# A change to a kernel

A Trainium2 kernel in raw Bass. Each change is traced through the code before it is run; then its result is given, and at the end why.

## The inputs

From the reference program:

~~~python
D_MODEL = 1024
BATCH = 1
SEQ = 128
DEPTH = 2
DEC_BATCH = 1
DEC_SEQ = 1024
PAST_LEN = 128
GRID_W = 64
N_MIXERS = 2
N_DIFF_LAYERS = (DEPTH + 1) // 2
N_GQA_LAYERS = DEPTH // 2
DIFF_HEADS = 8
DIFF_HEAD_DIM = 64
DIFF_WIDTH = DIFF_HEADS * 2 * DIFF_HEAD_DIM
GQA_HEADS = 16
GQA_KV_HEADS = 4
GQA_GROUP = GQA_HEADS // GQA_KV_HEADS
GQA_HEAD_DIM = 64
GQA_Q_WIDTH = GQA_HEADS * GQA_HEAD_DIM
GQA_KV_WIDTH = GQA_KV_HEADS * GQA_HEAD_DIM
ROPE_DIM = 64
ROPE_THETA = 10000.0
D_FF = 2816
CONV_WIDTH = 3
Q_BLOCK = 128
NORM_EPS = 1e-6
N_MOD = 6
kernel_name = "hybrid_diffattn_gqa_convffn_dit_step"
_drawn_inputs = setup_inputs
def setup_inputs(seed: int = 0) -> dict:
    key = jax.random.key(seed)
    ks = jax.random.split(key, 25)
    nrm = lambda k, shape: jax.random.normal(k, shape, jnp.float32)
    dh2 = 2 * DIFF_HEAD_DIM
    return {
        "x_prompt": nrm(ks[0], (BATCH, SEQ, D_MODEL)),
        "x_sample": nrm(ks[1], (DEC_BATCH, DEC_SEQ, D_MODEL)),
        "cache_k_diff": nrm(ks[2], (DEC_BATCH, N_DIFF_LAYERS, DIFF_HEADS, PAST_LEN, dh2)),
        "cache_v_diff": nrm(ks[3], (DEC_BATCH, N_DIFF_LAYERS, DIFF_HEADS, PAST_LEN, dh2)),
        "cache_k_gqa": nrm(ks[4], (DEC_BATCH, N_GQA_LAYERS, GQA_KV_HEADS, PAST_LEN, GQA_HEAD_DIM)),
        "cache_v_gqa": nrm(ks[5], (DEC_BATCH, N_GQA_LAYERS, GQA_KV_HEADS, PAST_LEN, GQA_HEAD_DIM)),
        "c": nrm(ks[6], (DEC_BATCH, D_MODEL)),
        "c_ctx": nrm(ks[7], (D_MODEL,)),
        "mod_w": nrm(ks[8], (DEPTH, D_MODEL, N_MOD * D_MODEL)) * D_MODEL ** -0.5,
        "mod_b": nrm(ks[9], (DEPTH, N_MOD * D_MODEL)) * 0.02,
        "norm_attn": 1.0 + 0.05 * nrm(ks[10], (DEPTH, D_MODEL)),
        "norm_ffn": 1.0 + 0.05 * nrm(ks[11], (DEPTH, D_MODEL)),
        "w_qkv_diff": nrm(ks[12], (N_DIFF_LAYERS, D_MODEL, 3 * DIFF_WIDTH)) * D_MODEL ** -0.5,
        "w_o_diff": nrm(ks[13], (N_DIFF_LAYERS, DIFF_WIDTH, D_MODEL)) * DIFF_WIDTH ** -0.5,
        "lambda_diff": 0.1 * nrm(ks[14], (N_DIFF_LAYERS, 4, DIFF_HEAD_DIM)),
        "subln_diff": 1.0 + 0.05 * nrm(ks[15], (N_DIFF_LAYERS, dh2)),
        "w_qkv_gqa": nrm(ks[16], (N_GQA_LAYERS, D_MODEL, GQA_Q_WIDTH + 2 * GQA_KV_WIDTH)) * D_MODEL ** -0.5,
        "w_o_gqa": nrm(ks[17], (N_GQA_LAYERS, GQA_Q_WIDTH, D_MODEL)) * GQA_Q_WIDTH ** -0.5,
        "q_norm_gqa": 1.0 + 0.05 * nrm(ks[18], (N_GQA_LAYERS, GQA_HEAD_DIM)),
        "k_norm_gqa": 1.0 + 0.05 * nrm(ks[19], (N_GQA_LAYERS, GQA_HEAD_DIM)),
        "w_up": nrm(ks[20], (DEPTH, D_MODEL, 2 * D_FF)) * D_MODEL ** -0.5,
        "conv_w": nrm(ks[21], (DEPTH, CONV_WIDTH, 2 * D_FF)) * CONV_WIDTH ** -0.5,
        "conv_b": nrm(ks[22], (DEPTH, 2 * D_FF)) * 0.02,
        "w_down": nrm(ks[23], (DEPTH, D_FF, D_MODEL)) * D_FF ** -0.5,
        "final_norm": 1.0 + 0.05 * nrm(ks[24], (D_MODEL,)),
    }
def setup_inputs(seed=0):
    import zlib
    import numpy as np
    out = dict(_drawn_inputs(seed))
    spreads = {}
    factors = {'cache_k_gqa': 5.487, 'cache_v_gqa': 5.064, 'q_norm_gqa': 8.0, 'conv_b': 3.801}
    for name, (base, spread) in spreads.items():
        noise = np.random.default_rng([zlib.crc32(name.encode()), seed]).standard_normal(out[name].shape)
        drawn = base * np.exp(spread * noise) if base else spread * noise
        out[name] = __import__('jax').numpy.asarray(drawn.astype(out[name].dtype))
    for name, factor in factors.items():
        out[name] = (out[name] * factor).astype(out[name].dtype)
    return out
~~~

## The kernel

This version passes the check below. Parts that the changes do not touch are left out, as marked.

~~~python
from collections import namedtuple
from contextlib import ExitStack
import numpy as np
import concourse.bass as bass
from concourse import mybir
F32 = mybir.dt.float32
F32R = mybir.dt.float32r
ALU = mybir.AluOpType
ACT = mybir.ActivationFunctionType
AX = mybir.AxisListType
P = 128
D = 1024
KC = D // P
NS = 1024
NP = 128
T = NS + NP
TT = T // P
NB = 384
NN = T // NB
# ... lines 20 to 22 left out
HEADS = 8
DH = 64
SCALE = DH ** -0.5
KW = PAST + NS + NP
QT = NS // P
# ... lines 28 to 45 left out
class Turns:
    def __init__(self, uses, own):
        self.order, self.place, self.prior = {}, {}, {}
        count, turns = {}, 0
        for use in uses:
# ... lines 51 to 54 left out
            place, turns = "AB"[turns % 2], turns + 1
            self.place[use], self.prior[use] = place, count.get(place, 0)
            count[place] = count.get(place, 0) + 1
    def bank(self, use):
        return {"A": WORK, "B": WORK + 1}[self.place[use]]
    def done(self, use):
        return self.order[use] + 1
# ... lines 62 to 64 left out
    def wait_read(self, eng, free, use):
        eng.wait_ge(free[self.place[use]], self.prior[use] + 1)
# ... lines 67 to 83 left out
        g.PS = ctx.enter_context(nc.psum_tensor("psum", [P, 8, 512], F32))
        g.ident = sb("ident", [P, P])
        g.ones_d = sb("ones_d", [P, 1])
        g.ones_v = sb("ones_v", [P, 1])
        g.ones_h = sb("ones_h", [P, 2])
        g.half = sb("half", [P, 4])
# ... lines 90 to 100 left out
        g.one = sb("one", [P, 1])
# ... lines 102 to 139 left out
def linear_bank(g, pe, bank, wh, wl, n, half=None):
    ks = range(KC) if half is None else range(half * KC // 2, (half + 1) * KC // 2)
    for k in ks:
        last = product(pe, g.PS[:, bank, 0:NB], wh[:, k, :], wl[:, k, :], g.Hh[:, k, n * NB:(n + 1) * NB],
                       g.Hl[:, k, n * NB:(n + 1) * NB], k == ks[0], k == ks[-1])
    return last
OUT_DMAS = (1, 4)
def load_out_weights(g, eng, layer, m, sem):
# ... lines 148 to 150 left out
    rows = g.a.w_o_gqa[0].rearrange("(p u i d) n -> u d p i n", p=2, u=2, i=4)
    for u in range(2):
        for p in range(2):
            eng.dma_start(g.wr[u * DH:(u + 1) * DH, m % 2, 4 * p:4 * p + 4, :],
                          rows[u, :, p, :, m * P:(m + 1) * P]).then_inc(sem, 16)
# ... lines 156 to 158 left out
def next_out_weights(g, sp, b, layer):
    sp.wait_ge(b.wo_lo, 1)
    load_out_weights(g, sp, layer, 2, b.wo_in0)
    sp.wait_ge(b.wo_lo, 2)
    load_out_weights(g, sp, layer, 3, b.wo_in1)
def out_weights_in(sp, b, layer):
    sp.wait_ge(b.wo_in0, 2 * 16 * OUT_DMAS[layer])
    sp.wait_ge(b.wo_in1, 2 * 16 * OUT_DMAS[layer])
def first_out_weights_hi(g, act, b, layer, m):
    act.wait_ge((b.wo_in0, b.wo_in1)[m], 16 * OUT_DMAS[layer])
    act.activation(g.wh[:, m, :, :], g.wr[:, m, :, :], ACT.Copy).then_inc(b.wo_hi, 1)
def first_out_weights_lo(g, pool, b, m):
# ... lines 171 to 199 stand in the diff
        pool.wait_ge(b.y_split, pieces + start + 2)
        for save, part in ((g.oh_save, hi), (g.ol_save, lo)):
            pool.dma_start(save[bass.ds(h, 1), :, cols].rearrange("o p t -> (o p) t"), part.bitcast(F32)).then_inc(b.y_out, 16)
def add_gated(g, dve, m, n, bank, gate):
    for lo, hi, cond in ((n * NB, min((n + 1) * NB, NS), 0), (max(n * NB, NS), (n + 1) * NB, 1)):
        if lo < hi:
            last = dve.scalar_tensor_tensor(g.x[:, m, lo:hi], g.PS[:, bank, lo - n * NB:hi - n * NB],
# ... lines 207 to 220 left out
class Norm:
    def __init__(self, g, b, index, which, order, stat_banks, full=None):
        self.g, self.b, self.index, self.which, self.order = g, b, index, which, order
# ... lines 224 to 230 left out
        self.full = full
# ... lines 232 to 242 left out
    def add(self, pool, e):
# ... lines 244 to 247 left out
        done = sums_before(self.order, e)
# ... lines 249 to 262 left out
    def root(self, pool, n):
        pool.wait_ge(self.b.ms_d, self.n0 + n + 1)
        pool.tensor_tensor(self.b.r[:, n, :], self.b.ms[:, n, :], self.g.half[:, 0:3], ALU.pow).then_inc(self.b.r_d, 1)
# ... lines 266 to 274 left out
        for lo, hi, cond in token_parts(n):
# ... lines 276 to 284 left out
        for lo, hi, cond in token_parts(n):
# ... lines 286 to 294 left out
        for lo, hi, cond in token_parts(n):
# ... lines 296 to 308 left out
        last = dve.tensor_tensor(
            g.mod[:, 16 * s:16 * s + 16, cond].rearrange("p (j k) -> p j k", j=4),
            src.rearrange("p (k j c) -> p c j k", k=4, j=4)[:, cond],
            g.par[:, PC_MB + 16 * s:PC_MB + 16 * s + 16].rearrange("p (j k) -> p j k", j=4), ALU.add)
# ... lines 313 to 318 left out
        last = dve.scalar_tensor_tensor(g.coef[:, i, :, cond], g.mod[:, sc:sc + KC, cond], 1.0, g.par[:, w:w + KC], ALU.add, ALU.mult)
    return last
def phase_input(g):
    nc, a, PS = g.nc, g.a, g.PS
# ... lines 323 to 334 left out
    with stack, nc.Block() as block:
# ... lines 336 to 394 left out
        def _(pool):
# ... lines 396 to 412 left out
            for t in range(3, TT):
                pool.wait_ge(b.x_t, 2 * (t - 2))
                pool.wait_ge(b.x_sq, t - 2)
                src = a.x_sample[0, t * P:(t + 1) * P, :] if t < QT else a.x_prompt[0, :, :]
# ... lines 417 to 505 left out
def phase_trunk(g, layer):
    nc, PS = g.nc, g.PS
# ... lines 508 to 521 left out
    LAST = GROUPS - 1
    END_COLS = [(0, NB), (NB, 2 * NB), (2 * NB, PADT)]
# ... lines 524 to 531 left out
    with stack, nc.Block() as block:
        @block.sync
        def _(sp):
# ... lines 535 to 559 left out
            if nx:
# ... lines 561 to 563 left out
                for n in range(NN):
                    sp.wait_ge(b.dn_add, DN * (GROUPS - 1) + KC * (n + 1))
                    cols = slice(n * NB, (n + 1) * NB)
# ... lines 567 to 727 left out
        def _(pe):
# ... lines 729 to 740 left out
            def up(i, j, first, last):
# ... lines 742 to 744 left out
                for n in range(NN):
                    bank = linear_bank(g, pe, 3 * (j % 2) + n, g.wh[:, j % 2], g.wl[:, j % 2], n)
# ... lines 747 to 816 left out
        def _(dve):
# ... lines 818 to 829 left out
            def mult(i, j):
# ... lines 831 to 890 left out
            def end_conv(n, step):
# ... lines 892 to 894 left out
                lo, hi = END_COLS[n]
# ... lines 896 to 902 left out
            def end_mult(n):
                lo, hi = END_COLS[n]
# ... lines 905 to 934 left out
def phase_final(g):
    nc, a, PS = g.nc, g.a, g.PS
# ... lines 937 to 939 left out
    y_out = [b.y_out0, b.y_out1]
# ... lines 941 to 990 left out
        for half in range(2):
# ... lines 992 to 1012 left out
def keys(t):
    return NKEY if t < QT else P
TILES = QT + 1
# ... lines 1016 to 1018 left out
PAIRS = [(0, 2), (2, 2), (4, 2), (6, 2), (8, 1)]
def transposes(g, pe, out, row, c0, n):
    for c in range(n):
        last = pe.transpose(out[:, c * P:(c + 1) * P], row[:, (c0 + c) * P:(c0 + c + 1) * P], g.ident[:, :])
    return last
def value_chunk(t0, c):
    return c if t0 < QT else KW // P - 1
def phase_diff_attention(g):
    nc, a, PS = g.nc, g.a, g.PS
    w = chunks(a.w_qkv_diff[0])
    b, stack = scope(g, "da", {
        "cos": ([P, NS], F32), "sin": ([P, NS], F32),
        "q": ([P, T], F32), "k": ([P, KW], F32), "vt": ([P, T], F32),
# ... lines 1032 to 1043 stand in the diff
    PIECE = {at: m for m, at in enumerate(SLOTS[:SLICES * KC])}
    ROUNDS = HEADS * TILES
    LAST = HEADS - 1
    def slice_uses(h, s):
        m = SLOTS.index((h, s)) if (h, s) in SLOTS else None
        if m is None or m > SLICES * KC:
            return []
        return [("MT", m // KC - 1)] * (m > 0 and m % KC == 0) + [("M", m)] * (m < SLICES * KC)
# ... lines 1052 to 1055 left out
    Y0 = 3
    def at(r):
        return (r // TILES, r % TILES)
    def project_use(r):
        h, s = at(r)
        return ("W", h + 1) + PROJ[s] if h < LAST else None
# ... lines 1062 to 1071 stand in the diff
        return [("BC",) + u[1:] for u in (weighted(r - 2) if r >= 2 else [])]
    def in_front(r):
        uses, tile = [], turned_tile(r)
        if tile:
            uses.append(("T",) + tile + (0,))
        uses += means(r) + spreads(r)
        if r < ROUNDS and at(r)[0] < LAST:
            uses += {2: [("ck", at(r)[0] + 1)], 3: [("ko", at(r)[0] + 1)]}.get(at(r)[1], [])
        return uses
    def behind(r):
        uses, tile = [], turned_tile(r)
        if tile and tile[1] < QT:
            uses.append(("T",) + tile + (1,))
            if rider(r) is None:
                uses.append(("T",) + tile + (2,))
# ... lines 1087 to 1096 stand in the diff
    def blocks_of(use):
        t, i = use[2:]
        return (0, 1) if t == QT else ((0, 4), (4, 4), (8, 1))[i]
# ... lines 1100 to 1121 stand in the diff
        eng.dma_start(b.mw[:, :, :].rearrange("p j n -> p (j n)"), rows[:, 0:1024]).then_inc(b.mw_in, 16)
        eng.dma_start(g.wr[:, 1, :, :].rearrange("p k n -> p (k n)"), rows[:, 1024:2048]).then_inc(b.mw_in, 16)
    def unit(h, x):
        return 3 * h + UNIT[x]
    def slot(h, x):
        return unit(h, x) % 2
    def transposed(eng, r):
# ... lines 1129 to 1131 left out
        else:
            eng.wait_ge(b.full, ring.done(("T",) + tile + (0 if tile[1] == QT else 2,)))
    with stack, nc.Block() as block:
        @block.sync
        def _(sp):
            def load_w(h, x):
                if unit(h, x) > 2:
                    sp.wait_ge(b.w_lo, unit(h, x) - 2)
                col = COL[x] + h
                sp.dma_start(g.wr[:, 0, :, :], w[:, :, col * P:(col + 1) * P]).then_inc(b.w_in, 16)
            def one(ap, h):
                return ap[0, 0, h]
            def cached_keys(h):
                if h:
                    sp.wait_ge(b.ko_out, 16 * h)
                sp.dma_start(b.ck[:, :], one(a.cache_k_diff, h)).then_inc(b.ck_in, 16)
# ... lines 1148 to 1150 left out
            def projected(h, x):
                if h == 0:
                    sp.wait_ge(b.ahead, len(AHEAD))
# ... lines 1154 to 1171 left out
            for h in range(HEADS):
                if h < LAST:
                    cached_keys(h + 1)
                else:
                    sp.wait_ge(b.w_lo, 3 * HEADS - 2)
                    sp.wait_ge(b.full, ring.done(("W", LAST, "v", 2)))
# ... lines 1178 to 1184 stand in the diff
                    load_w(h + 1, "v")
                for i in range(NN):
                    ring.wait_read(sp, free, ("vt", h, i))
                sp.dma_start(one(a.new_v_diff, h), b.v[:, KW // P - 1, :]).then_inc(b.v_out, 16)
# ... lines 1189 to 1191 left out
                new_keys(h + 1)
                if h + 2 < HEADS:
                    load_w(h + 2, "k")
# ... lines 1195 to 1201 stand in the diff
            out_weights_in(sp, b, 0)
            sp.wait_ge(b.ko_out, 16 * HEADS)
            sp.wait_ge(b.v_out, 16 * HEADS + 16)
        @block.scalar
        def _(act):
            def w_hi(h, x):
                act.wait_ge(b.w_in, 16 * (unit(h, x) - 1))
                act.activation(g.wh[:, slot(h, x), :, :], g.wr[:, 0, :, :], ACT.Copy).then_inc(b.w_hi, 1)
            def projected(use, src, sem, tile=None):
                h, x, n = use[1:]
# ... lines 1212 to 1219 stand in the diff
                act.wait_ge(b.full, ring.done(use))
                if x == "k" and n == 0:
# ... lines 1222 to 1231 stand in the diff
                    act.wait_ge(b.v_out, 16 * h + 16)
                act.wait_ge(b.full, ring.done(use))
                act.activation(b.v[:, 1 + 3 * i:4 + 3 * i, :], PS[:, ring.bank(use), 0:NB].rearrange("p (c q) -> p c q", c=3), ACT.Copy)\
                    .then_inc(free[ring.place[use]], 1)
            def keys_out(use):
                if use[0] == "ko":
                    if use[1]:
                        act.wait_ge(b.ck_in, 16 * use[1] + 16)
# ... lines 1240 to 1243 left out
                act.activation(dst, spot(use), ACT.Copy).then_inc(b.ck_d, 1)
            def softmax(r):
                t = at(r)[1]
                if r >= 2:
                    transposed(act, r - 2)
                for m in range(2):
                    e = b.e0[:, r % 2, :] if m == 0 else b.e1[:, :]
                    act.wait_ge(b.nmax, 2 * r + m + 1)
# ... lines 1252 to 1273 stand in the diff
                    if use[0] in ("ck", "ko"):
# ... lines 1275 to 1281 stand in the diff
            load_slice(act, 0, 0)
            for (x, n), bank in AHEAD.items():
                projected(("W", 0, x, n), PS[:, bank, :], b.ahead)
# ... lines 1285 to 1305 left out
            round_out(ROUNDS)
            round_out(ROUNDS + 1)
        @block.gpsimd
        def _(pool):
            def w_lo(h, x):
# ... lines 1311 to 1323 stand in the diff
            pool.dma_start(b.sin[:, :], a.rope_sin).then_inc(b.y_out, 16)
            w_lo(0, "v")
            w_lo(1, "k")
# ... lines 1327 to 1347 stand in the diff
                h, x, n = use[1:]
                bank = ring.bank(use)
                if n == 0:
                    pe.wait_ge(b.w_lo, unit(h, x) - 1)
                ring.wait_free(pe, free, use)
                if tile is not None:
                    transposes(g, pe, PS[:, bank, NB:NB + P], b.e0[:, (TILES * tile[0] + tile[1]) % 2, :], 8, 1).then_inc(b.turned, 1)
                linear_bank(g, pe, bank, g.wh[:, slot(h, x)], g.wl[:, slot(h, x)], n).then_inc(b.full, 1)
            def mod_piece(use):
                m, bank = use[1], ring.bank(use)
# ... lines 1358 to 1362 left out
            def mod_rows(use):
                ring.wait_read(pe, free, ("M", KC * use[1] + KC - 1))
                ring.wait_free(pe, free, use)
                transposes(g, pe, PS[:, ring.bank(use), :], b.acc[:, :], 0, 4).then_inc(b.full, 1)
            def tile_transposes(use):
                h, t = use[1:3]
                c0, n = blocks_of(use)
                if use[3] == 0:
                    pe.wait_ge(b.prob, TILES * h + t + 1)
                ring.wait_free(pe, free, use)
                transposes(g, pe, PS[:, ring.bank(use), :], b.e0[:, (TILES * h + t) % 2, :], c0, n).then_inc(b.full, 1)
            def value_rows(use):
                ring.wait_read(pe, free, ("W", use[1], "v", 2))
                ring.wait_free(pe, free, use)
                transposes(g, pe, PS[:, ring.bank(use), :], b.vt[:, :], 3 * use[2], 3).then_inc(b.full, 1)
            def key_rows(use):
                h = use[1]
                if use[0] == "ck":
                    pe.wait_ge(b.ck_in, 16 * h + 16)
                    src = b.ck[:, :]
                else:
                    ring.wait_read(pe, free, ("W", h, "k", 2))
# ... lines 1385 to 1418 stand in the diff
                elif use[0] == "PV":
                    weighted_values(use, r)
                else:
                    {"M": mod_piece, "MT": mod_rows, "T": tile_transposes, "vt": value_rows, "ck": key_rows, "ko": key_rows,
                     "ST": mean_square, "BC": spread}[use[0]](use)
# ... lines 1424 to 1426 left out
            def scores(r):
# ... lines 1428 to 1431 left out
                pe.wait_ge(b.ck_d, 2 * (h + 1 + (h < LAST and t > 3)) - (h < LAST and t == 3))
                for n, key, width in spans:
                    for x, (q, k) in enumerate(((b.nqh, b.nkh), (b.nql, b.nkh), (b.nqh, b.nkl))):
                        for m in range(2):
                            rows = slice(m * DH, (m + 1) * DH)
# ... lines 1437 to 1442 left out
            pe.wait_ge(b.ahead, len(AHEAD))
            for r in range(ROUNDS):
# ... lines 1445 to 1452 left out
                for use in behind(r):
                    do(use, r)
            pe.wait_ge(b.exp, 2 * ROUNDS)
# ... lines 1456 to 1470 stand in the diff
                n = 2 * ROPE_STEPS * h + (ROPE_STEPS if x == "q" else 0) + steps[0]
                link = Chain(dve, b.rope, n)
                for step in steps:
# ... lines 1474 to 1482 left out
            dve.wait_ge(b.y_out, 16)
            dve.tensor_scalar(b.wsub[:, :], g.par[:, PC_SUB:PC_SUB + 1], 1.0 - LAMBDA_INIT, None, ALU.mult).then_inc(b.sub, 1)
            dve.wait_ge(b.sub, 1)
            def maximum(r, m):
                t = at(r)[1]
                dve.wait_ge(b.s_mm, 2 * r + m + 1)
                dve.reduce_max(b.nb[:, m:m + 1], banks(g, m, t), AX.XY if t < QT else AX.X, negate=True).then_inc(b.nmax, 1)
            def combine(r):
                t = at(r)[1]
                link = Chain(dve, b.soft, 3 * r)
                e0, e1 = b.e0[:, r % 2, 0:keys(t)], b.e1[:, 0:keys(t)]
                dve.wait_ge(b.exp, 2 * r + 2)
                link(dve.reciprocal(b.rl[:, :], b.l[:, 1:2]))
                link(dve.scalar_tensor_tensor(b.c2[:, :], b.l[:, 0:1], b.rl[:, :], g.lam[:, 0:1], ALU.mult, ALU.mult))
# ... lines 1497 to 1519 stand in the diff
                src = PS[:, ring.bank(use), :]
                if use[0] == "MT":
                    done = add_mod_bias(g, dve, use[1] + 1, src)
                elif use[1] % KC == 0:
                    done = dve.tensor_copy(b.acc[:, :], src)
# ... lines 1525 to 1527 left out
                done.then_inc(free[ring.place[use]], 1)
            dve.wait_ge(b.ck_d, 2)
            rope(0, "k", range(ROPE_STEPS))
            rope(0, "q", range(ROPE_STEPS))
            for r in range(ROUNDS):
# ... lines 1533 to 1539 left out
                if h < LAST and s in K_ROPE:
                    if s == min(K_ROPE):
                        dve.wait_ge(b.ck_d, 2 * h + 4)
                    rope(h + 1, "k", K_ROPE[s])
                if h < LAST and s in Q_ROPE:
                    rope(h + 1, "q", Q_ROPE[s])
# ... lines 1546 to 1556 stand in the diff
    for m in range(2):
        last = pe.matmul(out[m * DH:(m + 1) * DH, :], r[:, m:m + 1].to_broadcast([P, DH]), g.ident[:, :], start=True, stop=True)
# ... lines 1559 to 1568 left out
PAIR_AT = {2: 0, 4: 1, 6: 2, 8: 3, 9: 4}
def gqa_filler(j, s):
    uses = [("PV", j, PAIR_AT[s])] if s in PAIR_AT else []
# ... lines 1572 to 1584 left out
def gqa_in_front(j, s):
    uses = gqa_transposes(j, s)
# ... lines 1587 to 1597 left out
class Places:
    def __init__(self, uses):
        self.index, self.prior, self.place, count = {}, {}, {}, {}
        for i, (use, place) in enumerate(uses):
# ... lines 1602 to 1604 left out
    def done(self, use):
        return self.index[use] + 1
# ... lines 1607 to 1609 left out
    def wait_read(self, eng, free, use):
        eng.wait_ge(free[self.place[use]], self.prior[use] + 1)
    def number(self, use):
        return {"F": WORK, "C": WORK + 1}.get(self.place[use], self.place[use])
    def bank(self, g, use):
        return g.PS[:, self.number(use), :]
    def rows(self, g, use, n):
        return g.PS[:, self.number(use), 0:n * P].rearrange("p (c q) -> p c q", c=n)
def phase_gqa_attention(g):
    nc, a, PS = g.nc, g.a, g.PS
# ... lines 1620 to 1628 left out
    free = {"F": b.free0, "C": b.free1, 0: b.free2, 1: b.free3, 2: b.free4}
    w_in = [b.w_in0, b.w_in1]
    BC0 = 2 * P
    early = b.pt[:, :, :, :].rearrange("p m c q -> p (m c q)")
    k = [early[:, p * KW:(p + 1) * KW] for p in range(2)]
    vt = [early[:, 2 * KW:2 * KW + T], early[:, 0:T]]
    ko = early[:, 2 * KW + T:2 * KW + T + 2 * P].rearrange("p (u t) -> p u t", u=2)
    ck = early[:, 2 * KW + T + 2 * P:2 * KW + T + 4 * P].rearrange("p (u t) -> p u t", u=2)
    ksq, krot = b.e[:, 0, :], b.e[:, 1, 0:NS]
    rk = b.y[:, 0, 0:4 * TT].rearrange("p (u t m) -> p u t m", u=2, t=TT)
    UNITS = [("K", 0), ("Q", 0), ("K", 1), ("V", 0), ("V", 1)] + [("Q", j) for j in range(1, HEADS)]
    unit = {x: i for i, x in enumerate(UNITS)}
# ... lines 1641 to 1645 left out
    ring = Places([(u, "FC"[i % 2]) for i, u in enumerate(FIRST)]
                  + [(u, gqa_place(u)) for j in range(HEADS) for s in range(STEPS) for u in gqa_transposes(j, s) + gqa_filler(j, s)])
    SIDE = {u: i + 1 for i, u in enumerate(["ck", "KS0", "KB0", "QS0", "KS1", "ko0", "KB1", "ko1"])}
    ROPE_END = {("K", 0): 5, ("Q", 0): 10, ("K", 1): 15}
    ROPE_END.update({("Q", j): 15 + 5 * j for j in range(1, HEADS)})
# ... lines 1651 to 1656 stand in the diff
        return x + ((NN - 1, 1) if x[0] == "Q" and x[1] else (NN - 1,))
    def loaded(x):
        same = [u for u in UNITS[2:unit[x] + 1] if unit[u] % 2 == unit[x] % 2]
        return 16 * sum(2 if u[0] == "Q" else 1 for u in same)
    with stack, nc.Block() as block:
        @block.sync
        def _(sp):
# ... lines 1664 to 1673 left out
            def swap_queries(j):
                if j == 0:
                    sp.wait_ge(b.ahead, len(AHEAD))
# ... lines 1677 to 1727 left out
        def _(act):
# ... lines 1729 to 1733 left out
            def copy_out(use, dst, cols, parts=1):
                act.wait_ge(b.full, ring.done(use))
                src = ring.bank(g, use)[:, 0:cols]
# ... lines 1737 to 1743 left out
            def keys_out(p, n):
                cols = slice(n * NB, (n + 1) * NB)
                src, sem = source(("K", p, n))
# ... lines 1747 to 1756 left out
            def queries_out(j, n):
                cols = slice(n * NB, (n + 1) * NB)
                src, sem = source(("Q", j, n))
# ... lines 1760 to 1763 left out
            def queries_half_out(j, n, half):
                cols = slice(n * NB, (n + 1) * NB)
                if half == 0:
                    src, sem = source(("Q", j, n, 0))
# ... lines 1768 to 1831 left out
            for j in range(HEADS):
                for s in range(STEPS):
# ... lines 1834 to 1838 left out
                    for use in gqa_transposes(j, s):
                        if use not in gqa_on_vector(j, s):
                            m, t, (c0, n) = use[3], use[2], groups_of(use[2])[use[4]]
                            act.wait_ge(b.full, ring.done(use))
                            act.activation(b.pt[:, m, c0:c0 + n, (t % 2) * P:(t % 2 + 1) * P], ring.rows(g, use, n), ACT.Copy)\
                                .then_inc(free[ring.place[use]], 1)
# ... lines 1845 to 1854 left out
        def _(pool):
# ... lines 1856 to 1860 left out
            def root(x):
                if x in (("K", 0), ("Q", 0), ("K", 1)):
                    pool.wait_ge(b.ms_d, MEAN[x])
                else:
                    ring.wait_read(pool, free, ("QS", x[1]))
                pool.tensor_tensor(root_of(x), root_of(x), g.half[:, 0:1].to_broadcast([P, 2 * TT]), ALU.pow).then_inc(b.r_d, 1)
# ... lines 1867 to 1873 stand in the diff
            w_lo(("V", 0))
            root(("Q", 0))
            w_lo(("V", 1))
            root(("K", 1))
# ... lines 1878 to 1890 left out
            pool.wait_ge(b.y_split, 2 * len(PAIRS) * HEADS)
        @block.tensor
        def _(pe):
            def project(x, n, half=None):
# ... lines 1895 to 1898 left out
                linear_bank(g, pe, ring.number(use), g.wh[:, i % 2], g.wl[:, i % 2], n, half).then_inc(b.full, 1)
# ... lines 1900 to 1942 left out
            def tile_transposes(use):
# ... lines 1944 to 1947 left out
                c0, n = groups_of(t)[i]
# ... lines 1949 to 1952 left out
            def weighted_values(j, p):
# ... lines 1954 to 1961 left out
                t, nk = t0 + n - 1, keys(t0) // P
# ... lines 1963 to 1998 left out
            pe.wait_ge(b.ck_d, 2)
# ... lines 2000 to 2005 left out
            for j in range(HEADS):
                for s in range(STEPS):
# ... lines 2008 to 2010 left out
                    if 0 < s < TILES:
                        scores(j, s)
                    if s == TILES and j + 1 < HEADS:
                        scores(j + 1, 0)
                    for use in gqa_transposes(j, s)[len(front):]:
                        tile_transposes(use)
# ... lines 2017 to 2023 stand in the diff
                        elif use[0] == "QS":
                            ring.wait_free(pe, free, use)
                            mean_squares(ring.bank(g, use)[:, 0:2 * TT], b.sq, 3 * NN + NN * use[1]).then_inc(b.full, 1)
# ... lines 2027 to 2033 stand in the diff
            def guard(x, src):
                c = MEAN[x]
                if c > 1:
                    dve.wait_ge(b.r_d, c - 1)
                return dve.tensor_scalar(root_of(x), src, EPS, None, ALU.add)
# ... lines 2039 to 2048 left out
            def key_guard(p):
                dve.wait_ge(b.side, SIDE[f"KS{p}"])
                guard(("K", p), PS[:, 0, 0:2 * TT]).then_inc(b.ms_d, 1)
            def normal_keys(p):
                dve.wait_ge(b.side, SIDE[f"KB{p}"])
                for n in range(NN):
                    s = slice(PAST + n * NB, PAST + (n + 1) * NB)
                    dve.scalar_tensor_tensor(k[p][:, s], k[p][:, s], g.par[:, PC_KN:PC_KN + 1], PS[:, 1 + n, 0:NB], ALU.mult,
                                             ALU.mult).then_inc(b.normed, 1)
# ... lines 2058 to 2066 left out
            def sums(j, p):
                t0, n = PAIRS[p]
# ... lines 2069 to 2090 left out
            for j in range(HEADS):
                for s in range(STEPS):
                    uses = gqa_on_vector(j, s)
# ... lines 2094 to 2140 left out
~~~

## The check

Each version is built for the chip and then run in the instruction-level simulator with its race detector on. The run must end, and the outputs must be finite and agree with the reference within bounds. A version can fail by a data race, a semaphore race, a deadlock, NaN or inf, wrong values, a read of memory that it has not written, or a refusal by the build. The simulator fills memory that was never written with NaN and refuses most reads of bytes that still belong to an earlier tile.

## Change 1, to the kernel above

~~~diff
--- before.py
+++ after.py
@@ -171,29 +171,26 @@
     pool.wait_ge(b.wo_hi, m + 1)
     pool.tensor_tensor(g.wl[:, m, :, :], g.wr[:, m, :, :], g.wh[:, m, :, :].bitcast(F32), ALU.subtract).then_inc(b.wo_lo, 1)
 OUT_LOADS = 16 * 2 * (HEADS - 1)
-def out_bank_ahead(g, pe, b, e, start):
+def out_bank_ahead(g, pe, b, e, split):
     m, n = WO_AHEAD[e]
     if n == 0:
         pe.wait_ge(b.wo_lo, m + 1)
     if e == 0:
         pe.wait_ge(b.o_in, OUT_LOADS)
-    pe.wait_ge(b.y_split, 2 * (len(PAIRS) * (HEADS - 1) + 2 + n) + start)
+    pe.wait_ge(b.y_split, split[n])
     return linear_bank(g, pe, WO_BANK[e], g.wh[:, m], g.wl[:, m], n)
 def load_outputs(g, sp, b):
     for k in range(HEADS - 1):
         sp.dma_start(g.Hh[:, k, :].bitcast(F32), g.oh_save[k]).then_inc(b.o_in, 16)
         sp.dma_start(g.Hl[:, k, :].bitcast(F32), g.ol_save[k]).then_inc(b.o_in, 16)
-def store_output(g, pool, b, h, p, last, y, start):
-    t0, n = PAIRS[p]
-    pieces = 2 * (len(PAIRS) * h + p)
-    cols = slice(t0 * P, (t0 + n) * P)
-    y = y[:, 0:n * P]
+def store_output(g, pool, b, h, unit, cols, y, last, start):
+    pieces, n = 2 * unit, cols.stop - cols.start
     if last:
         hi, lo = g.Hh[:, HEADS - 1, cols], g.Hl[:, HEADS - 1, cols]
     else:
-        hi, lo = b.yh[:, 0:n * P], b.yl[:, 0:n * P]
+        hi, lo = b.yh[:, 0:n], b.yl[:, 0:n]
         pool.wait_ge(b.y_out, 16 * pieces + 16)
-    pool.tensor_tensor(hi, y, g.one[:, :].to_broadcast([P, n * P]), ALU.mult).then_inc(b.y_split, 1)
+    pool.tensor_tensor(hi, y, g.one[:, :].to_broadcast([P, n]), ALU.mult).then_inc(b.y_split, 1)
     pool.wait_ge(b.y_split, pieces + start + 1)
     pool.tensor_tensor(lo, y, hi.bitcast(F32), ALU.subtract).then_inc(b.y_split, 1)
     if not last:
@@ -1032,12 +1029,12 @@
         "nqh": ([P, 2, T], F32R), "nql": ([P, 2, T], F32R), "nkh": ([P, 2, KW], F32R), "nkl": ([P, 2, KW], F32R),
         "rot": ([P, NS], F32), "mw": ([P, 2, 512], F32), "acc": ([P, 512], F32),
         "v": ([P, KW // P, P], F32), "e0": ([P, 2, NKEY], F32), "e1": ([P, NKEY], F32),
-        "pt": ([P, TT, 2 * P], F32), "o": ([P, 2, 2 * P], F32), "sq": ([P, 2, 2 * P], F32), "y": ([P, 2, 2 * P], F32),
-        "yh": ([P, 2 * P], F32R), "yl": ([P, 2 * P], F32R), "ck": ([P, P], F32),
+        "pt": ([P, TT, P], F32), "o": ([P, 2, P], F32), "sq": ([P, 2, P], F32), "y": ([P, 2, P], F32),
+        "yh": ([P, P], F32R), "yl": ([P, P], F32R), "ck": ([P, P], F32),
         "nb": ([P, 2], F32), "l": ([P, 2], F32), "rl": ([P, 1], F32), "c2": ([P, 1], F32), "el": ([P, TT], F32),
-        "ms": ([P, 5, 2], F32), "r": ([P, 5, 2], F32), "wsub": ([P, 1], F32)},
+        "ms": ([P, TT], F32), "r": ([P, TT], F32), "wsub": ([P, 1], F32)},
         "tab w_in w_hi w_lo free0 free1 ahead mw_in coef full s_mm nmax exp prob rope kswap qswap turned"
-        " ck_in cv_in ck_d ko_out v_out ms_d r_d y_d y_out sub soft y_split wo_in0 wo_in1 wo_hi wo_lo o_in", reused=True)
+        " ck_in cv_in ck_d sq_d ko_out v_out ms_d r_d y_d y_out sub soft y_split wo_in0 wo_in1 wo_hi wo_lo o_in", reused=True)
     free = {"A": b.free0, "B": b.free1}
     SLICES = 5
     SLOTS = [(h, s) for h in range(HEADS - 1) for s in (3, 4, 5, 6, 7, 8)]
@@ -1062,10 +1059,7 @@
     def turned_tile(r):
         return at(r - 2) if r >= 2 else None
     def weighted(r):
-        if r < 2:
-            return []
-        h, t = at(r - 2)
-        return [("PV", h, t // 2)] if t % 2 or t == QT else []
+        return [("PV",) + at(r - 2)] if r >= 2 else []
     def means(r):
         return [("ST",) + u[1:] for u in (weighted(r - 1) if r >= 1 else [])]
     def spreads(r):
@@ -1087,10 +1081,10 @@
         if r >= ROUNDS:
             return uses + weighted(r)
         h, s = at(r)
+        uses += {1: [("vt", h, 0)], 2: [("vt", h, 2)]}.get(s, [])
         if h < LAST:
             uses.append(project_use(r))
-        uses += slice_uses(h, s) + weighted(r)
-        return uses + {1: [("vt", h, 0)], 2: [("vt", h, 1), ("vt", h, 2)]}.get(s, [])
+        return uses + slice_uses(h, s) + weighted(r) + ([("vt", h, 1)] if s == 1 else [])
     def rider(r):
         tile = turned_tile(r)
         return tile if tile and tile[1] < QT and r < ROUNDS and at(r)[0] < LAST else None
@@ -1100,22 +1094,19 @@
     FIRST = [("W", 0, "k", 2), ("ck", 0), ("ko", 0), ("W", 0, "q", 2), ("W", 0, "v", 0), ("W", 0, "v", 1), ("W", 0, "v", 2)]
     AHEAD = {("k", 0): 0, ("q", 0): 2, ("k", 1): 1, ("q", 1): 3}
     END = [u for r in (ROUNDS, ROUNDS + 1) for u in in_front(r) + behind(r)] \
-        + [("ST", LAST, 4), ("BC", LAST, 3), ("BC", LAST, 4)]
+        + [("ST", LAST, QT), ("BC", LAST, QT - 1), ("BC", LAST, QT)]
+    TAIL = [u for u in END if u[0] in ("ST", "BC")]
     ring = Turns(FIRST + [u for r in range(ROUNDS) for u in in_front(r) + behind(r)] + END, ("ST", "BC", "ck", "ko"))
     RIDERS = [r for r in range(ROUNDS) if rider(r)]
     UNIT = {"k": 0, "q": 1, "v": 2}
     COL = {"q": 0, "k": HEADS, "v": 2 * HEADS}
-    def pair(h, p):
-        return len(PAIRS) * h + p
+    SPLIT = [2 * (TILES * LAST + 3 * n + 3) + Y0 for n in range(2)]
     def spot(use):
         if use[0] == "ST":
-            return PS[:, 0, NB:NB + 2]
-        if use[0] == "BC":
-            n = PAIRS[use[2]][1]
-            if use[1] == LAST and use[2] >= 2:
-                return PS[:, 3, 0:n * P].rearrange("p (c q) -> p c q", c=n)
-            return PS[:, 3:3 + n, NB:NB + P]
-        return PS[:, {"ck": 5, "ko": 4}[use[0]], NB:NB + P]
+            return PS[:, 0, NB:NB + 1]
+        return PS[:, {"BC": 3, "ck": 5, "ko": 4}[use[0]], NB:NB + P]
+    def unit_of(use):
+        return TILES * use[1] + use[2]
     def load_slice(eng, h, k):
         s = h + 1
         rows = a.mod_w[s // 3, k * P:(k + 1) * P, mod_columns(s)]
@@ -1178,7 +1169,7 @@
                     sp.wait_ge(b.full, ring.done(("M", SLICES * KC - 1)))
                     first_out_weights(g, sp, b, 0)
                 if h:
-                    sp.wait_ge(b.full, ring.done(("PV", h - 1, 4)))
+                    sp.wait_ge(b.full, ring.done(("PV", h - 1, QT)))
                 sp.wait_ge(b.v_out, 16 * h + 16)
                 sp.dma_start(b.v[:, 0, :], one(a.cache_v_diff, h)).then_inc(b.cv_in, 16)
                 if h < LAST:
@@ -1195,7 +1186,7 @@
                 swap_queries(h + 1)
                 if h + 2 < HEADS:
                     load_w(h + 2, "q")
-            sp.wait_ge(b.y_out, 32 * len(PAIRS) * LAST + 16)
+            sp.wait_ge(b.y_out, 32 * TILES * LAST + 16)
             load_outputs(g, sp, b)
             next_out_weights(g, sp, b, 0)
             sp.wait_ge(b.o_in, OUT_LOADS)
@@ -1212,8 +1203,7 @@
                 dst, off = {"k": (b.k, PAST), "q": (b.q, 0), "v": (b.vt, 0)}[x]
                 done = act.activation(dst[:, off + n * NB:off + (n + 1) * NB], src[:, 0:NB], ACT.Copy, scale=SCALE if x == "q" else 1.0)
                 if tile is not None:
-                    c = tile[1] % 2 * P
-                    done = act.activation(b.pt[:, 8, c:c + P], src[:, NB:NB + P], ACT.Copy)
+                    done = act.activation(b.pt[:, 8, :], src[:, NB:NB + P], ACT.Copy)
                 done.then_inc(sem, 1)
             def project_out(use, tile=None):
                 h, x, n = use[1:]
@@ -1222,10 +1212,9 @@
                     act.wait_ge(b.rope, 2 * ROPE_STEPS * (h - 1) + ROPE_STEPS)
                 projected(use, PS[:, ring.bank(use), :], free[ring.place[use]], tile)
             def tile_out(use):
-                t, (c0, n) = use[2], blocks_of(use)
+                c0, n = blocks_of(use)
                 act.wait_ge(b.full, ring.done(use))
-                act.activation(b.pt[:, c0:c0 + n, (t % 2) * P:(t % 2 + 1) * P],
-                               PS[:, ring.bank(use), 0:n * P].rearrange("p (c q) -> p c q", c=n), ACT.Copy).then_inc(free[ring.place[use]], 1)
+                act.activation(b.pt[:, c0:c0 + n, :], PS[:, ring.bank(use), 0:n * P].rearrange("p (c q) -> p c q", c=n), ACT.Copy).then_inc(free[ring.place[use]], 1)
             def value_out(use):
                 h, i = use[1:]
                 if i == 0:
@@ -1252,22 +1241,24 @@
                     act.activation(like_banks(e, t), banks(g, m, t), ACT.Exp, bias=b.nb[:, m:m + 1],
                                    accum_out=b.l[:, m:m + 1]).then_inc(b.exp, 1)
             def outputs(use):
-                h, p = use[1:]
-                n, i = PAIRS[p][1] * P, pair(h, p)
+                i = unit_of(use)
                 if i >= 2:
                     act.wait_ge(b.y_d, i - 1)
                 act.wait_ge(b.full, ring.done(use))
-                act.activation(b.sq[:, i % 2, 0:n], PS[:, ring.bank(use), 0:n], ACT.Square)
-                act.activation(b.o[:, i % 2, 0:n], PS[:, ring.bank(use), 0:n], ACT.Copy).then_inc(free[ring.place[use]], 1)
+                act.activation(b.sq[:, i % 2, :], PS[:, ring.bank(use), 0:P], ACT.Square).then_inc(b.sq_d, 1)
+                act.activation(b.o[:, i % 2, :], PS[:, ring.bank(use), 0:P], ACT.Copy).then_inc(free[ring.place[use]], 1)
             def next_slice(r):
                 m = PIECE.get(at(r))
                 if m is not None and m + 1 < len(PIECE):
                     act.wait_ge(b.full, ring.done(("M", m)))
                     load_slice(act, (m + 1) // KC, (m + 1) % KC)
             def round_out(r):
-                for use in in_front(r) + behind(r):
+                early = [u for u in in_front(r) + behind(r) if u[0] == "T" or (u[0] == "vt" and u[2] != 1)]
+                for use in early:
                     if use[0] == "T":
                         tile_out(use)
+                    else:
+                        value_out(use)
                 if r < ROUNDS:
                     softmax(r)
                 for use in in_front(r) + behind(r):
@@ -1275,7 +1266,7 @@
                         keys_out(use)
                     if use[0] == "W":
                         project_out(use, rider(r))
-                    if use[0] == "vt":
+                    if use[0] == "vt" and use not in early:
                         value_out(use)
                     if use[0] == "PV":
                         outputs(use)
@@ -1311,13 +1302,14 @@
                 pool.wait_ge(b.w_hi, unit(h, x) - 1)
                 pool.tensor_tensor(g.wl[:, slot(h, x), :, :], g.wr[:, 0, :, :], g.wh[:, slot(h, x), :, :].bitcast(F32),
                                    ALU.subtract).then_inc(b.w_lo, 1)
-            def root(h, p):
-                n = PAIRS[p][1]
-                pool.wait_ge(b.ms_d, pair(h, p) + 1)
-                pool.tensor_tensor(b.r[:, p, 0:n], b.ms[:, p, 0:n], g.half[:, 0:n], ALU.pow).then_inc(b.r_d, 1)
-            def store(h, p):
-                pool.wait_ge(b.y_d, pair(h, p) + 1)
-                store_output(g, pool, b, h, p, h == LAST, b.y[:, pair(h, p) % 2, :], Y0)
+            def root(use):
+                t = use[2]
+                pool.wait_ge(b.ms_d, unit_of(use) + 1)
+                pool.tensor_tensor(b.r[:, t:t + 1], b.ms[:, t:t + 1], g.half[:, 0:1], ALU.pow).then_inc(b.r_d, 1)
+            def store(use):
+                h, t = use[1:]
+                pool.wait_ge(b.y_d, unit_of(use) + 1)
+                store_output(g, pool, b, h, unit_of(use), slice(t * P, (t + 1) * P), b.y[:, unit_of(use) % 2, :], h == LAST, Y0)
             pool.memset(b.v[:, KW // P - 1, :], 0.0).then_inc(b.v_out, 16)
             for i in range(Y0):
                 pool.memset(b.y[:, 0, i:i + 1], 0.0).then_inc(b.y_split, 1)
@@ -1327,21 +1319,18 @@
             for r in range(ROUNDS):
                 h, s = at(r)
                 for use in means(r):
-                    root(*use[1:])
+                    root(use)
                 for use in spreads(r):
-                    store(*use[1:])
+                    store(use)
                 if h < LAST and s in (1, 4):
                     w_lo(h + 1, W_HI_AT[s])
                 if h + 2 < HEADS and s == 7:
                     w_lo(h + 2, "k")
                 if h == LAST and s in (2, 3):
                     first_out_weights_lo(g, pool, b, s - 2)
-            store(LAST, 2)
-            root(LAST, 3)
-            root(LAST, 4)
-            store(LAST, 3)
-            store(LAST, 4)
-            pool.wait_ge(b.y_split, 2 * len(PAIRS) * HEADS + Y0)
+            for use in TAIL:
+                (root if use[0] == "ST" else store)(use)
+            pool.wait_ge(b.y_split, 2 * TILES * HEADS + Y0)
         @block.tensor
         def _(pe):
             def project(use, tile):
@@ -1385,34 +1374,32 @@
                     src = b.k[:, NKEY:KW]
                 pe.transpose(spot(use), src, g.ident[:, :]).then_inc(b.full, 1)
             def weighted_values(use, tile_round):
-                h, p = use[1:]
-                t0, n = PAIRS[p]
-                out, nk = PS[:, ring.bank(use), :], keys(t0) // P
+                h, t = use[1:]
+                out, nk = PS[:, ring.bank(use), :], keys(t) // P
                 ring.wait_free(pe, free, use)
-                if p == 0:
+                if t == 0:
                     pe.wait_ge(b.cv_in, 16 * h + 16)
-                t = t0 + n - 1
                 for c in range(nk):
                     if c in (0, 4):
                         ring.wait_read(pe, free, ("T", h, t, c // 4))
                     if c == 8:
                         last_use = project_use(tile_round) if rider(tile_round) else ("T", h, t, 2)
                         ring.wait_read(pe, free, last_use)
-                    last = pe.matmul(out[:, 0:n * P], b.v[:, value_chunk(t0, c), :], b.pt[:, c, 0:n * P],
+                    last = pe.matmul(out[:, 0:P], b.v[:, value_chunk(t, c), :], b.pt[:, c, :],
                                      start=c == 0, stop=c == nk - 1)
                 last.then_inc(b.full, 1)
             def mean_square(use):
-                h, p = use[1:]
-                ring.wait_read(pe, free, ("PV", h, p))
-                for i in range(PAIRS[p][1]):
-                    last = pe.matmul(spot(use)[:, i:i + 1], b.sq[:, pair(h, p) % 2, i * P:(i + 1) * P], g.ones_v[:, :], start=True, stop=True)
-                last.then_inc(b.full, 1)
+                i = unit_of(use)
+                pe.wait_ge(b.sq_d, i + 1)
+                if use in TAIL and i > unit_of(TAIL[0]):
+                    pe.wait_ge(b.ms_d, i)
+                pe.matmul(spot(use), b.sq[:, i % 2, :], g.ones_v[:, :], start=True, stop=True).then_inc(b.full, 1)
             def spread(use):
-                h, p = use[1:]
-                pe.wait_ge(b.r_d, pair(h, p) + 1)
-                for i in range(PAIRS[p][1]):
-                    last = pe.matmul(spot(use)[:, i, :], b.r[:, p, i:i + 1].to_broadcast([P, P]), g.ident[:, :], start=True, stop=True)
-                last.then_inc(b.full, 1)
+                i, t = unit_of(use), use[2]
+                pe.wait_ge(b.r_d, i + 1)
+                if use in TAIL:
+                    pe.wait_ge(b.y_d, i)
+                pe.matmul(spot(use), b.r[:, t:t + 1].to_broadcast([P, P]), g.ident[:, :], start=True, stop=True).then_inc(b.full, 1)
             def do(use, r):
                 if use[0] == "W":
                     project(use, rider(r))
@@ -1456,15 +1443,12 @@
             for r in (ROUNDS, ROUNDS + 1):
                 for use in in_front(r) + behind(r):
                     do(use, r)
-                out_bank_ahead(g, pe, b, r - ROUNDS, Y0)
+                out_bank_ahead(g, pe, b, r - ROUNDS, SPLIT)
             for use in END[-3:]:
-                if use == ("ST", LAST, 4):
-                    pe.wait_ge(b.ms_d, pair(LAST, 3) + 1)
-                if use == ("BC", LAST, 4):
-                    out_bank_ahead(g, pe, b, 2, Y0)
-                    pe.wait_ge(b.y_d, pair(LAST, 3) + 1)
+                if use == ("BC", LAST, QT):
+                    out_bank_ahead(g, pe, b, 2, SPLIT)
                 do(use, ROUNDS + 2)
-            out_bank_ahead(g, pe, b, 3, Y0).then_inc(b.ahead, 1)
+            out_bank_ahead(g, pe, b, 3, SPLIT).then_inc(b.ahead, 1)
         @block.vector
         def _(dve):
             def rope(h, x, steps):
@@ -1497,23 +1481,20 @@
                 dve.scalar_tensor_tensor(e0, e1, b.c2[:, :], e0, ALU.mult, ALU.add).then_inc(b.prob, 1)
                 link(dve.scalar_tensor_tensor(b.el[:, t:t + 1], b.l[:, 0:1], EPS, b.l[:, 0:1], ALU.mult, ALU.mult))
             def mean_square(use, r=None):
-                h, p = use[1:]
-                t0, n = PAIRS[p]
+                t = use[2]
                 if r is None:
                     dve.wait_ge(b.full, ring.done(use))
                 else:
                     dve.wait_ge(b.s_mm, 2 * r + 1)
-                dve.tensor_tensor(b.ms[:, p, 0:n], b.el[:, t0:t0 + n], spot(use)[:, 0:n], ALU.add).then_inc(b.ms_d, 1)
+                dve.tensor_tensor(b.ms[:, t:t + 1], b.el[:, t:t + 1], spot(use), ALU.add).then_inc(b.ms_d, 1)
             def normalise(use, r=None):
-                h, p = use[1:]
-                n, i = PAIRS[p][1], pair(h, p)
-                rows = lambda ap: ap[:, 0:n * P].rearrange("p (c q) -> p c q", c=n)
+                i = unit_of(use)
                 if r is None:
                     dve.wait_ge(b.full, ring.done(use))
                 else:
                     dve.wait_ge(b.s_mm, 2 * r + 2)
                 dve.wait_ge(b.y_split, 2 * i + Y0 - 2)
-                dve.scalar_tensor_tensor(rows(b.y[:, i % 2, :]), rows(b.o[:, i % 2, :]), b.wsub[:, :], spot(use), ALU.mult, ALU.mult)\
+                dve.scalar_tensor_tensor(b.y[:, i % 2, :], b.o[:, i % 2, :], b.wsub[:, :], spot(use), ALU.mult, ALU.mult)\
                     .then_inc(b.y_d, 1)
             def accumulate(use):
                 dve.wait_ge(b.full, ring.done(use))
@@ -1546,11 +1527,8 @@
                 combine(r)
                 for use in slice_uses(h, s):
                     accumulate(use)
-            normalise(("BC", LAST, 2))
-            mean_square(("ST", LAST, 3))
-            mean_square(("ST", LAST, 4))
-            normalise(("BC", LAST, 3))
-            normalise(("BC", LAST, 4))
+            for use in TAIL:
+                (mean_square if use[0] == "ST" else normalise)(use)
             for i in range(1, 4):
                 coefficients(g, dve, i)
 def broadcast_heads(g, pe, out, r):
@@ -1651,6 +1629,7 @@
     ROPE_AT = {5: (0,), 6: (1, 2), 8: (3, 4)}
     MEAN = {("K", 0): 1, ("Q", 0): 2, ("K", 1): 3}
     MEAN.update({("Q", j): 3 + j for j in range(1, HEADS)})
+    SPLIT = [2 * (len(PAIRS) * (HEADS - 1) + 2 + n) for n in range(2)]
     def root_of(x):
         return (rk[:, x[1], :, :] if x[0] == "K" else b.r[:, x[1] % 2, :, :]).rearrange("p a b -> p (a b)")
     def last_bank(x):
@@ -1867,7 +1846,8 @@
             def store(j, p):
                 done = len(PAIRS) * j + p
                 pool.wait_ge(b.y_d, done + 1)
-                store_output(g, pool, b, j, p, j == HEADS - 1, b.y[:, done % 2, :], 0)
+                t0, n = PAIRS[p]
+                store_output(g, pool, b, j, done, slice(t0 * P, (t0 + n) * P), b.y[:, done % 2, 0:n * P], j == HEADS - 1, 0)
             pool.dma_start(b.sin[:, :], a.rope_sin).then_inc(b.y_out, 16)
             w_lo(("K", 1))
             root(("K", 0))
@@ -2017,7 +1997,7 @@
                     if (j, s) == (HEADS - 1, STEPS - 1):
                         ring.wait_read(pe, free, ("T", j, QT - 1, 0, 1))
                         ring.wait_read(pe, free, ("T", j, QT - 1, 0, 2))
-                        out_bank_ahead(g, pe, b, 0, 0)
+                        out_bank_ahead(g, pe, b, 0, SPLIT)
                     for use in gqa_filler(j, s):
                         if use[0] == "Q":
                             project(use[:2], *use[2:])
@@ -2027,7 +2007,7 @@
                         else:
                             weighted_values(*use[1:])
             for e in range(1, len(WO_AHEAD)):
-                last = out_bank_ahead(g, pe, b, e, 0)
+                last = out_bank_ahead(g, pe, b, e, SPLIT)
             last.then_inc(b.ahead, 1)
         @block.vector
         def _(dve):
~~~

### Trace

1. Hunks in order.
- `out_bank_ahead` takes a `split` list; `store_output` takes a unit number and a column slice.
- Scope: `pt`, `o`, `sq`, `y`, `yh`, `yl` halve to 128 columns, `ms` and `r` become [P, TT], and a semaphore `sq_d` is added.
- `weighted` yields one PV per tile. In `behind`, the vt uses move: vt 0 (s=1) and vt 2 (s=2) before W, vt 1 (s=1) last.
- END, TAIL, SPLIT, `spot` and `unit_of`: ST is one column of bank 0, BC is bank 3 columns 384 to 511.
- SP waits are restated by tile: PV `(h-1, QT)` and `y_out` 32·TILES·LAST+16.
- ACT: `pt` destinations; `outputs` increments `sq_d` on Square and `free` on Copy; `round_out` copies T, vt 0 and vt 2 before softmax.
- Pool: `root` and `store` per tile, TAIL loop.
- PE: `weighted_values`, `mean_square` and `spread` per tile; `mean_square` waits on `sq_d`, no longer on the PV read.
- DVE: per-tile `mean_square` and `normalise`, TAIL loop.
- GQA: `SPLIT` and the `store_output` arguments only.

2. Counts of `y_split`. Three memsets give Y0=3, then two per tile. `SPLIT[0]` = 2·(63+3)+3 = 135 covers tiles 0 to 2 of head 7, which are columns 0 to 383. `SPLIT[1]` = 141 covers tiles up to 5, columns to 767. Final wait: 2·72+3 = 147, matching 72 stores. GQA: 2·(35+2+n) equals the old expression with start 0. Closed.

3. Counts of `y_out`. The sin load gives 16; each non-last store gives 32. Unit i waits 32i+16, the stores through i-1, so `yh`/`yl` are free. SP's 32·63+16 is all of heads 0 to 6. Closed by `pool.wait_ge(b.y_out, 16 * pieces + 16)`.

4. Reuse of the two `sq`/`o`/`y` slots. PV unit i is in round i+2, ST in i+3, BC in i+4. `outputs` for i waits `y_d` i-1, so normalise of i-2 is done, which implies its ST. Normalise waits `y_split` 2i+1, which is units 0 to i-2 stored. Does this make a cycle? Normalise(i-2) is in DVE round i+2 and waits for scores of that round, which PE issues without PV(i). No cycle shows.

5. TAIL order. Round 72 gives ST(7,6), BC(7,5); round 73 gives ST(7,7), BC(7,6); then ST(7,8), BC(7,7), BC(7,8). ST(7,7), i=70, waits `ms_d` 70, reached by mean_square(7,6). BC(7,6), i=69, waits `y_d` 69, reached by normalise(7,5). PE, Pool and DVE walk these uses in the same order; no deadlock.

6. `round_out` and the value buffer against the previous head. KW/P = 10 chunks. vt i writes `b.v[:, 1 + 3 * i:4 + 3 * i, :]`: vt 0 is 1–3, vt 1 is 4–6, vt 2 is 7–9. PV(h-1,7) reads 0–8 in round s=0; ACT has waited for its `full` in `outputs` before s=1. PV(h-1,8) reads chunk 9 only, in s=1, and vt 2 overwrites chunk 9 in s=2 after ACT's wait for that PV. The write side closes.

7. Is the value buffer filled before PV(h,0) reads it? PV(h,0) now comes in round s=2, the same round as vt 2; previously the first pair came at s=3. For h<7 the ring uses in s=2 are T0, T1, vt 2, W, PV. Turns alternates A and B over uses that are not `own`, so PV has vt 2's place, and PV's `ring.wait_free` needs vt 2's copy. `wait_free`'s body is left out, but the place and prior counts show which earlier user it protects against. This case closes.

8. Same question for h=7, round 65. `rider(r)` demands `at(r)[0] < LAST`, so it is None and T2 joins the list. There is no W, and `slice_uses(7, 2)` is empty because SLOTS covers h below 7. The ring uses are T0, T1, T2, vt 2, PV: places A, B, A, B, A (or the reverse). PV now follows T2 in its place, and vt 2 sits in the other one.
The other PE waits in `weighted_values` are `cv_in` 16·7+16, the reads of T(7,0,0) at c=0, T(7,0,1) at c=4, and at c=8 `("T", h, t, 2)`. ACT's early loop issues T0, T1, T2, vt 2 in that order, so all three T copies precede vt 2. None of these waits requires the vt 2 copy. The matmuls of c=7 and c=8 read `b.v[:, 7, :]` and `b.v[:, 8, :]`, the very bytes `value_out(("vt", 7, 2))` writes.

9. Could another edge order that copy before the matmul? The cached-value load that gives `cv_in` waits on PV(6,8) and `v_out`, both earlier than vt 2. Scores of round 65 precede `behind(65)`. PE issues the vt 2 transpose itself, but its copy is on ACT. The Trainium skill states that engines synchronise only through semaphores. SP's `ring.wait_read(sp, free, ("vt", h, i))` only guards the store. Nothing orders ACT's write with PE's read: a race, and head 6 values may be read.

10. Does splitting `sq_d` from `free` lose an order for `o`? Previously ST waited for the PV read, which includes the Copy. Now Square alone releases ST. For most units PE's later ring uses wait for the Copy before BC. For (7,7), PV(7,8) is two turns later and waits for it. For (7,8) no ring use follows. The chain is sq_d 72, ST, `ms_d`, root, BC, then normalise reading `b.o[:, 1, :]`; `out_bank_ahead` waits `wo_lo`, `o_in` and `y_split` only. The Copy is queued after Square, so Square's increment does not prove it finished. This is a second missing edge, on every schedule, though the delay is long and values are likely right there.

11. Bank 3 reuse by BC in consecutive rounds. In heads 0 to 6 the old pairs 3 and 4 were already consecutive in bank 3 columns 384 on; the guarding lines of PE's loop are left out, so this carries no weight. Operands: ST output [P,1] and BC [P,128] are fp32 in one bank; DVE reads one PSUM tensor each. Legal.

12. Weighing. Buffers shrink, so space is fine; counts and liveness close. Two accesses lack an order: PE's read of `b.v` chunks 7 and 8 in round 65 against ACT's vt 2 copy, met first, and DVE's read of `o` for tile (7,8). A race detector working from semaphore order should report the first whatever the timing. The forecast is a data race.

Verdict before the run: it fails with a data race (chance of passing: 5 in 100).

### Result

The version failed with a data race.

~~~text
RaceCondition: Single-core race (core 0)
WRITE(da_v) without proper synchronization with prior op READ(da_v) which is PE instruction #4386, but this WRITE is only synchronized with PE instructions through #4378.
Prior Instruction I-8335 :  PE Matmult out=[dt.float32@psum_set+3584:[[4096, 128], [1, 128]]] in=[dt.float32@da_pt_set+896:[[1152, 128], [1, 128]], dt.float32@da_v_set+896:[[1280, 128], [1, 128]]] start_tensor_calc=False stop_tensor_calc=False tile_size=(128, 128) tile_position=(0, 0) 
Current Instruction I-2361 : ACT Activation wait:S[da_full]>=464 out=[dt.float32@da_v_set+896:[[1280, 128], [1, 384]]] in=[dt.float32@psum_set+3072:[[4096, 128], [1, 384]], 0, 1, 0] func=ActivationFunctionType.Copy  update:S[da_free0]++1
~~~

## Trying a fix

Step 8's missing edge. `da_full` 464 is vt 2 of head 7, copying from bank 6 to `da_v` 896; PE #4378 ends its transposes and #4386 is chunk 7 of PV(7,0). PE must wait for that copy. Step 10's edge for `b.o` needs its own wait.

~~~diff
--- before.py
+++ after.py
@@ -1380,4 +1380,5 @@
                 if t == 0:
                     pe.wait_ge(b.cv_in, 16 * h + 16)
+                    ring.wait_read(pe, free, ("vt", h, 2))
                 for c in range(nk):
                     if c in (0, 4):
@@ -1491,4 +1492,5 @@
                 i = unit_of(use)
                 if r is None:
+                    ring.wait_read(dve, free, ("PV",) + use[1:])
                     dve.wait_ge(b.full, ring.done(use))
                 else:
~~~

ACT copies vt 2 before its softmax, after transposes that PE has already issued, so PE's new wait closes no cycle. The DVE wait names a PV copy that needs no later normalise, and it covers tile (7,8). Both reuse existing counts, and later increments of the place follow the counted ones. No space or count changes. The main risk is a hidden race in the left-out loops, such as the reuse of bank 3 between rounds. Chance of passing: 80 in 100.

The patched version passed the check.

The run confirms that the `vt` wait removes the reported race; the patched version was not run on a chip. The patch is a cure: PV(h,0) now waits for the vt 2 copy, which gives up their overlap in head 7, and PV per tile stays. The wait in `normalise` was not tested alone, so the run does not show whether the check needs it. PE's `mean_square` could carry that wait instead, as before the change.

## Why change 1 failed

The rule is that PE and ACT are ordered only by semaphores (the Trainium skill, the architecture page). Before the change the first PV came at s=3, after T copies that ACT queues behind all three value copies, so its T reads covered the value buffer too. A chip could be harmed: chunk 7 or 8 could still hold head 6's values (not run).

The trace in hindsight. Steps 8 and 9 decided it, and they hold.

Recounted: `SPLIT` 135 and 141, final wait 147, unit 71 for tile (7,8), `sq_d` 72. Step 7 rested on the left-out body of `wait_free`, step 11 on PE's left-out loop.

The results do not settle step 10's second gap, `b.o` of tile (7,8) read after `sq_d` alone. The patched version closes it with `ring.wait_read(dve, free, ("PV",) + use[1:])` where `r is None`; no run shows that gap failing alone.

To carry over. When a change moves a consumer into the same round as its producer's copy, recount the ring places for the last head too, where uses drop out or appear, because a shared bank may be the only edge between them.
